# Two-layer trunk: modulated norms, attention, convolution and gated projections

A Trainium2 kernel in Tile, and a series of changes to it. Each change is traced through the code, then its result is given.

The kernel runs an even and an odd layer over 640 token columns, with sixteen feature tiles kept as high and low parts in `hpool`. `run_tiles` streams weight quarters through `load_raw` and `split_w` in `wpool`, and `proj_q` accumulates three matmuls per weight block in PSUM, while `run_pairs` projects further tiles in pairs from derived operands. Each finished projection goes to a job, and generators in `prep` and `attn` are advanced between projections, so normalisation, softmax and value products are interleaved with the matmuls. Gates, attention results and residuals pass through the DRAM tiles `gdram`, `ydram`, `x0dram` and `xdram`. Tile inserts the semaphores, and slots of one tag go to tiles in the order in which the code first writes them.

## The inputs

The reference program's inputs, by name, type and shape:

~~~text
x_prompt: float32 [1, 128, 2048]
x_sample: float32 [1, 512, 2048]
cache_a_k: float32 [1, 1, 2, 256, 128]
cache_a_v: float32 [1, 1, 2, 256, 128]
cache_c_k: float32 [1, 1, 2, 4, 256, 128]
cache_c_v: float32 [1, 1, 4, 256, 256]
cache_d_k: float32 [1, 1, 2, 256, 128]
cache_d_v: float32 [1, 1, 2, 256, 128]
c: float32 [1, 2048]
c_ctx: float32 [2048]
norm_g: float32 [2, 2048]
ada_w: float32 [2, 2048, 6144]
ada_b: float32 [2, 6144]
ev_w_in: float32 [1, 2048, 6656]
ev_w_out: float32 [1, 2048, 2048]
a_q_norm: float32 [1, 128]
a_k_norm: float32 [1, 128]
a_sink: float32 [1, 8]
b_conv: float32 [1, 3, 1024]
od_w_in: float32 [1, 2048, 6656]
od_w_out: float32 [1, 2048, 2048]
c_q_norm: float32 [1, 128]
c_k_norm: float32 [1, 128]
c_lambda: float32 [1, 4, 128]
c_out_norm: float32 [1, 256]
d_q_norm: float32 [1, 128]
d_k_norm: float32 [1, 128]
~~~

## The kernel

This version passes the check below. Parts that the changes do not touch are left out, as marked.

~~~python
import math
from contextlib import ExitStack
import ml_dtypes
import numpy as np
import concourse.bass as bass
import concourse.tile as tile
from concourse import mybir
from concourse._compat import with_exitstack
F32 = mybir.dt.float32
F32R = mybir.dt.float32r
BF16 = mybir.dt.bfloat16
AF = mybir.ActivationFunctionType
ALU = mybir.AluOpType
AX = mybir.AxisListType
PSUM = bass.MemoryType.PSUM
DRAM = bass.MemoryType.DRAM
P = 128
D = 2048
KT = D // P
NS = 512
NP = 128
NT = NS + NP
HALF = NT // 2
CTX = 256
EPS = 1e-6
DONE = object()
LAM_INIT = 0.8 - 0.6 * math.exp(-0.3 * 1)
SCALE = P ** -0.5
SPLIT = slice(NS, NT)
EV = {n: o for n, o in zip(("q", "k", "v", "g", "u", "b", "c", "h"),
                           (0, 1024, 1280, 1536, 2560, 3584, 4608, 5632))}
OD = {n: o for n, o in zip(("cq", "ck", "cv", "cg", "dq", "dk", "dv", "dg"),
                           (0, 1024, 2048, 3072, 4096, 5120, 5376, 5632))}
P_BUFS = 4
W_BUFS = 4
TRANS = [0, 3, 4, 5]
GRACE = 3
RAW_AHEAD = 5
SPLIT_AHEAD = 3
N_FILL0 = 12
FILL0 = 1.2
FILL1 = 1.0
FILL1_FROM = 16
@with_exitstack
def trunk_kernel(ctx: ExitStack, tc: tile.TileContext, I: dict, O: dict):
    nc = tc.nc
    V, A, PE, G = nc.vector, nc.scalar, nc.tensor, nc.gpsimd
    const = ctx.enter_context(tc.tile_pool(name="const", bufs=1))
    hpool = ctx.enter_context(tc.tile_pool(name="h", bufs=1))
    wpool = ctx.enter_context(tc.tile_pool(name="w", bufs=W_BUFS))
    small = ctx.enter_context(tc.tile_pool(name="small", bufs=4))
    dram = ctx.enter_context(tc.tile_pool(name="scratch", bufs=1, space=DRAM))
    pproj = ctx.enter_context(tc.tile_pool(name="pproj", bufs=1, space=PSUM))
    pS = ctx.enter_context(tc.tile_pool(name="pS", bufs=1, space=PSUM))
    pT = ctx.enter_context(tc.tile_pool(name="pT", bufs=2, space=PSUM))
    def psT():
        return pT.tile([P, 512], F32, tag="T", name="T")
    def load_rows(dst, name):
        nc.sync.dma_start(dst, I[name][0].partition_broadcast(P))
    pools = {}
    def open_pool(name):
        pools[name] = tc.tile_pool(name=name, bufs=1, reuse_waits="tile")
        pools["cur"] = pools[name].__enter__()
    def close(name):
        pools.pop(name).__exit__(None, None, None)
    ident = const.tile([P, P], F32, name="ident")
    half = const.tile([P, 8], F32, name="half")
    V.memset(half, -0.5)
    sT = const.tile([P, KT, 32], F32, name="sT")
    V.memset(sT, 0.0)
    vec = const.tile([P, 160], F32, name="vec")
    open_pool("start")
    sp = pre = pools["cur"]
    rows_a = wpool.tile([P, P], F32, tag="raw", name="rows_a")
    def x_load(b):
        src = I["x_sample"][0, b * P:(b + 1) * P, :] if b < 4 else I["x_prompt"][0]
        ts = []
        for g in range(2):
            ts.append(hpool.tile([P, 1024], F32, tag=f"h{15 - 2 * b - g}", name="xb"))
            (nc.scalar if b < 2 else nc.sync).dma_start(ts[g], src[:, g * 1024:(g + 1) * 1024])
        return ts
    nc.sync.dma_start(rows_a[0:16, :], I["c"].rearrange("b (k p) -> (b k) p", p=P))
    nc.sync.dma_start(rows_a[16:32, :], I["c_ctx"].rearrange("(k p) -> k p", p=P))
    nc.sync.dma_start(ident, I["k_ident"])
    nc.sync.dma_start(rows_a[32:64, :], I["norm_g"].rearrange("l (k p) -> (l k) p", p=P))
    nc.sync.dma_start(rows_a[64:112, :], I["ada_b"][0].rearrange("(k p) -> k p", p=P))
    xs = [x_load(b) for b in range(5)]
    rows_b = wpool.tile([P, P], F32, tag="raw", name="rows_b")
    nc.gpsimd.dma_start(rows_b[0:48, :], I["ada_b"][1].rearrange("(k p) -> k p", p=P))
    nc.gpsimd.dma_start(rows_b[48:72, :], I["b_conv"][0].rearrange("t (k p) -> (t k) p", p=P))
    nc.gpsimd.dma_start(rows_b[72:74, :], I["c_out_norm"].rearrange("b (k p) -> (b k) p", p=P))
    for i, n in enumerate(("a_q_norm", "c_q_norm", "d_q_norm")):
        nc.gpsimd.dma_start(rows_b[74 + i:75 + i, :], I[n])
    ada_t = [pre.tile([P, 4096], F32, name=f"ada{i}") for i in range(2)]
    ada_sb = pre.tile([P, 512], F32, name="ada_sb")
    h_t = [pre.tile([P, NT], F32, name=f"ht{i}") for i in range(2)]
    th = wpool.tile([32, P], F32, tag="raw", name="th")
    A.activation(th, rows_a[0:32, :], AF.Tanh, scale=0.5)
    V.scalar_tensor_tensor(out=rows_a[0:32, :], in0=th, scalar=1.0, in1=rows_a[0:32, :],
                           op0=ALU.add, op1=ALU.mult)
    t0 = psT()
    PE.transpose(t0[:, 0:112], rows_a[0:112, :], ident[0:112, 0:112])
    PE.transpose(t0[:, 128:205], rows_b[0:77, :], ident[0:77, 0:77])
    V.tensor_scalar(sT[:, :, 0:2], t0[:, 0:32].rearrange("p (c k) -> p k c", c=2), 0.5, None, ALU.mult)
# ... lines 105 to 109 left out
    ones = const.tile([P, 32], F32, name="ones")
    V.memset(ones, 1.0)
    mod = [const.tile([P, 48, 2], F32, name=f"mod{l}") for l in range(2)]
    gsc = [const.tile([P, KT, 2], F32, name=f"gsc{l}") for l in range(2)]
    hgt = [const.tile([P, KT, 2], F32, name=f"hgt{l}") for l in range(2)]
# ... lines 115 to 124 left out
    def ada_src(l, cb, kt, n):
        return I["ada_w"][l, kt * P:(kt + n) * P, cb * 512:(cb + 1) * 512].rearrange("(k p) n -> p k n", p=P)
    def add_bias(l, cb, red, h=0, n=4):
        fs = slice(cb * 4 + 2 * h, cb * 4 + 2 * h + n)
        V.tensor_tensor(mod[l][:, fs, :], red, ada_b[l][:, fs][:, :, None].to_broadcast([P, n, 2]), op=ALU.add)
    def ada_on_pe(l, cb, h=0, n=4, spare=()):
        acc, m, wd = psT(), 2 if spare else 32 // n, n * P
        order, ws = list(range(KT)), []
        if spare:
            for i, s in enumerate(spare):
                w = hpool.tile([P, m, wd], F32, tag=f"h{s}", name="adah")
# ... lines 136 to 154 left out
        red = small.tile([P, n, 2], F32, tag="red", name="red", bufs=2)
# ... lines 156 to 159 left out
    def ada_on_dve(blocks, tags, parts=1, tie=lambda: None):
        wt, wd = tags[2:5], 512 // parts
        bufs = 3 if wt[0] == wt[1] else 1
        for l, cb in blocks:
            ap = pools["cur"]
            acc = [ap.tile([P, 512], F32, tag=tags[c], name=f"acc{c}", bufs=1) for c in range(2)]
# ... lines 166 to 169 left out
            for i in range(KT * parts):
                kt, h = i % KT, i // KT
                w = ap.tile([P, wd], F32, tag=wt[i % 3], name="adaw", bufs=bufs)
# ... lines 173 to 187 left out
            sb = ap.tile([P, 256], F32, tag=tags[5], name="ada_sb2", bufs=3 if tags[5] == wt[0] else 1)
# ... lines 189 to 199 left out
    def need(l, n, fill):
        while (l, 8 + n // 4) not in ready:
            next(fill)
    def split(hi, lo, x):
        A.activation(hi, x, AF.Copy)
        V.tensor_sub(lo, x, hi)
    hs = {}
    def new_h(k):
        t = hpool.tile([P, 2, NT], F32R, tag=f"h{k}", name=f"h{k}")
        hs[k] = t[:, 0, :], t[:, 1, :]
        return hs[k]
    def load_raw(w_ap, col, qd, js=(0, 4), queue=None):
        raw = wpool.tile([P, js[1] - js[0], P], F32, tag="raw", name="raw")
        (queue or nc.sync).dma_start(raw, w_ap[(qd * 4 + js[0]) * P:(qd * 4 + js[1]) * P, col:col + P]
                          .rearrange("(k p) n -> p k n", p=P))
        return raw
    mark = [None]
    def split_w(raw):
        wh = wpool.tile(raw.shape, F32R, tag="wh", name="wh")
        wl = wpool.tile(raw.shape, F32R, tag="wl", name="wl")
        split(wh, wl, raw)
        mark[0] = wl[:, 0, 0:1]
        return wh, wl
    HV = ((0, slice(0, HALF)), (1, slice(HALF, NT)))
    def proj_q(pp, part, qd, pos, halves=HV, alone=False, js=(0, 4)):
        wh, wl = part
        for half_i, sl in halves:
            ps = pp[half_i][:, 0:HALF]
            for j in range(*js):
                hi, lo = hs[qd * 4 + j]
                i = j - js[0]
                PE.matmul(ps, wh[:, i, :], hi[:, sl], start=(j == js[0] if alone else (pos == 0 and j == 0)), stop=False)
                PE.matmul(ps, wh[:, i, :], lo[:, sl], start=False, stop=False)
                PE.matmul(ps, wl[:, i, :], hi[:, sl], start=False, stop=(j == js[1] - 1 if alone else (pos == 3 and j == 3)))
    def new_pp(i):
        if i == 2:
            t = pS.tile([P, 1024], F32, tag="S", name="Sp")
            return t[:, 0:512], t[:, 512:1024]
        return tuple(pproj.tile([P, 512], F32, tag=f"p{h}{i}", name=f"p{h}") for h in "ab")
    prep, attn = [], []
    def advance(queue, n):
        for g in queue[:n]:
            if next(g, DONE) is DONE:
                queue.remove(g)
    def drain(queue):
        while queue:
            advance(queue, 1)
    credit, pace = [0.0], [0.0]
    def slot(fill=None, rate=0.0, steps=1.0):
        advance(prep, len(prep))
        pace[0] += steps
        while pace[0] >= 1.0:
            advance(attn, 1)
            pace[0] -= 1.0
        credit[0] += rate
        while credit[0] >= 1.0:
            next(fill, None)
            credit[0] -= 1.0
    def run_tiles(jobs, w_ap, make_h, fill=None, rate=0.0, ahead=None, order=(0, 1, 2, 3), before=None,
                  last=None, by_half=False, trans=[], grace=0, cut=None, summed=None, led=None, fill_from=0, lead_in=None, steps=lambda i: 1.0):
        if trans:
            lp = tc.tile_pool(name="lead", bufs=1, side="right")
            lead_pool = lp.__enter__()
            sums = {n: lead_pool.tile([P, NT], F32, name=f"sum{n}") for n in trans}
            held = [n for n in range(2 + len(trans)) if n not in trans]
            leads = [n for m in range(len(held) + 1) for n in trans[m:m + 1] + held[m:m + 1]]
            leads += trans[len(held) + 1:]
        else:
            leads, held, lp = list(range(min(3, len(jobs)) if make_h else 0)), [], None
        lead = len(leads)
        pps = {n: (sums[n][:, 0:HALF], sums[n][:, HALF:NT]) if n in trans
               else new_pp(1 + held.index(n) if trans else n) for n in leads}
        units = [(pos, qd, js) for pos, qd in enumerate(order) for js in (cut if cut and pos in (0, 3) else [(0, 4)])]
        for ui, (pos, qd, js) in enumerate(units if leads else ()):
            queue = nc.gpsimd if trans and ui else None
            raws = {n: load_raw(w_ap, jobs[n][0], qd, js, queue) for n in leads[:W_BUFS]}
            if ui == 0 and lead_in:
                lead_in()
            parts = {n: split_w(raws[n]) for n in raws}
            for hv in [HV[:1], HV[1:]] if by_half and pos == 0 else [HV]:
                for k in range(4 * qd + js[0], 4 * qd + js[1]):
                    make_h(k, hv) if by_half else make_h(k)
                for n in leads:
                    if ahead and n == leads[1] and ui + 1 < len(units):
                        ahead(*units[ui + 1][1:])
                    if n not in parts:
                        parts[n] = split_w(load_raw(w_ap, jobs[n][0], qd, js, nc.gpsimd if trans else None))
                    if n in trans:
                        pp = new_pp(0)
                        proj_q(pp, parts[n], qd, pos, alone=True, js=js)
                        for i, sl in HV:
                            if ui == 0:
                                A.copy(pps[n][i], pp[i][:, 0:HALF])
                            else:
                                V.tensor_add(pps[n][i], pps[n][i], pp[i][:, 0:HALF])
                        if summed:
                            summed(ui, n, pps[n])
                    else:
                        proj_q(pps[n], parts[n], qd, pos, hv, js=js)
                    advance(attn, 1)
        if led:
            led()
        quarters = [(col, qd) for col, _ in jobs[lead:] for qd in range(4)]
        raws, parts = {}, {}
        def run_ahead(t):
            for i in range(len(raws), min(t + RAW_AHEAD, len(quarters))):
                raws[i] = load_raw(w_ap, *quarters[i])
                j = len(parts)
                if j < t + SPLIT_AHEAD and j <= i:
                    parts[j] = split_w(raws[j])
            for j in range(len(parts), min(t + SPLIT_AHEAD, len(quarters))):
                parts[j] = split_w(raws[j])
        def begin(fn, pp):
            g = fn(pp)
# ... lines 314 to 370 left out
    def run_pairs(cols, w_ap, mov, room, begin, part, done, tail):
        ap = pools["cur"]
        W8 = KT // 2
        def load8(tag, col, k0, bufs):
            t = ap.tile([P, W8, P], F32, tag=tag, name=tag, bufs=bufs)
            nc.sync.dma_start(t, w_ap[k0 * P:(k0 + W8) * P, col:col + P].rearrange("(k p) n -> p k n", p=P))
            return t
# ... lines 378 to 386 left out
        def halves(t):
            return [t[:, 0:4, :], t[:, 4:8, :]]
        def operand(p, name):
# ... lines 390 to 392 left out
            if name == "N5":
                x = st8["x"] = ap.tile([P, W8, P], F32, tag="sx", name="sx", bufs=1)
# ... lines 395 to 397 left out
            if name == "P6":
                V.tensor_add(st8["x"], st8["x"], a("A11"))
                f = st8["f"] = ap.tile([P, W8, P], F32, tag="sf", name="sf", bufs=1)
# ... lines 401 to 410 left out
        MOV = {"Q1": "B11", "Q2": "B21", "N5": "T1", "P6": "T2", "P7": "T3", "P4": "T4", "Q3": "B22"}
# ... lines 412 to 414 left out
        def ahead(s):
            while len(parts) < min(s + SPLIT_AHEAD, 2 * len(seq)):
                i = len(parts)
                if i % 2 == 0:
                    ops[i // 2] = operand(*seq[i // 2])
                parts[i] = split_w(ops[i // 2][i % 2])
# ... lines 421 to 453 left out
        for i, (p, name) in enumerate(seq):
            ps, rows_ = pproj.tile([P, 512], F32, tag=f"p{'ab'[i % 2]}{i // 2 % 2}", name="pq")[:, 0:HALF], mov[MOV[name]]
# ... lines 456 to 477 left out
    def stage(ap, pp):
        s = ap.tile([P, NT], F32, tag="stg", name="stg", bufs=2)
# ... lines 480 to 482 left out
    def to_rows(src, sample):
        t = psT()
        for i, b in enumerate(range(4) if sample else (4,)):
            PE.transpose(t[:, i * P:(i + 1) * P], src(b), ident)
        return t if sample else t[:, 0:P]
    def cols_of(t):
        return lambda b: t[:, b * P:(b + 1) * P]
    def gate(ap, pp, dst):
        t = ap.tile([P, NT], F32, tag="stg", name="gt_t", bufs=2)
        for i, sl in HV:
            A.activation(t[:, sl], pp[i][:, 0:HALF], AF.Tanh, scale=0.5)
            V.scalar_tensor_tensor(out=dst[:, sl], in0=t[:, sl], scalar=1.0, in1=pp[i][:, 0:HALF],
                                   op0=ALU.add, op1=ALU.mult)
    def k_gen(ap, pp, tag, src, gain, new_out):
        raw = ap.tile([P, 2, P], F32, tag="ctxk", name="ctxk", bufs=1)
        nc.sync.dma_start(raw, src.rearrange("(c p) d -> p c d", p=P))
        x = stage(ap, pp)
        yield
        ss = small.tile([P, 5], F32, tag="ss", name="ss")
        kg = ap.tile([P, 5, P], F32, tag="rp", name="kg", bufs=3)
        junk = ap.tile([P, P * st["sets"]], F32, tag="junk", name="junk", bufs=1)[:, 0:P]
        for sample in (True, False):
            t = to_rows(cols_of(x), sample)
            for i, b in enumerate(range(4) if sample else (4,)):
                A.activation(junk, t[:, i * P:(i + 1) * P], AF.Square, accum_out=ss[:, b:b + 1])
            if sample:
                V.tensor_mul(kg[:, 0:4, :], t.rearrange("p (b f) -> p b f", b=4),
# ... lines 510 to 512 left out
        r = small.tile([P, 5], F32, tag="r", name="r")
        V.tensor_scalar(ss, ss, 1.0 / P, EPS, ALU.mult, ALU.add)
        G.tensor_tensor(r, ss, half[:, 0:5], op=ALU.pow)
        V.tensor_mul(kg, kg, r[:, :, None].to_broadcast([P, 5, P]))
        nc.gpsimd.dma_start(new_out, kg[:, 4, :])
        m1 = ap.tile([P, 4, P], F32, tag="rp", name="m1", bufs=3)
        m2 = ap.tile([P, 4, P], F32, tag="rp", name="m2", bufs=3)
# ... lines 520 to 530 left out
        hi, lo = (ap.tile([P, 896], F32R, tag=tag + t, name=tag + t) for t in "hl")
# ... lines 532 to 540 left out
    def q_gen(ap, pp, tag, gain, then=None, wait=True):
        x = ap.tile([P, NT], F32, tag="stg", name="qx", bufs=2)
        sq = ap.tile([P, NT], F32, tag="stg", name="qsq", bufs=2)
# ... lines 544 to 546 left out
        sw = ap.tile([P, NS], F32, tag="rp", name="qsw", bufs=3)
# ... lines 548 to 550 left out
        m = ap.tile([P, NS], F32, tag="rp", name="qm", bufs=3)
# ... lines 552 to 558 left out
        sb = ap.tile([96, 256], F32, tag="qs", name="qs", bufs=1)
        A.copy(sb, ss[0:96, 0:256])
        if wait:
            yield
# ... lines 563 to 565 left out
        u = small.tile([P, 6], F32, tag="ss", name="u")
        V.tensor_scalar(u.rearrange("p (j g) -> p j g", j=2),
                        t[:, 0:192].rearrange("p (j g x) -> p j g x", j=2, g=3)[:, :, :, 0], P * EPS, None, ALU.add)
        while len(attn) >= st["sets"]:
            advance(attn, 1)
        r6 = small.tile([P, 6], F32, tag="r" + tag, name="r" + tag, bufs=2)
        G.tensor_tensor(r6, u, half[:, 0:6], op=ALU.pow)
        r = [r6[:, c:c + 1] for c in (0, 3, 1, 4, 5)]
        hi, lo = (ap.tile([P, NT], F32R, tag=tag + t, name=tag + t, bufs=st["sets"]) for t in "hl")
        split(hi[:, 0:NS], lo[:, 0:NS], m)
        split(hi[:, SPLIT], lo[:, SPLIT], x[:, SPLIT])
        st[tag] = (hi, lo, r)
        if then:
            attn.append(then())
    def ctx_v(ap, src, hi, lo, w):
        raw = ap.tile([P, 2, w], F32, tag="ctxv", name="ctxv", bufs=1)
        nc.sync.dma_start(raw, src.rearrange("(c p) d -> p c d", p=P))
        split(hi[:, 0:2, :], lo[:, 0:2, :], raw)
    def v_gen(ap, pp, src, new_out, w=P, j=0, then=None):
        x = stage(ap, pp)
        yield
        if j == 0:
            drain(attn)
            st["v"] = tuple(ap.tile([P, 7, w], F32R, tag=t, name=t) for t in ("vh", "vl"))
            ctx_v(ap, src, *st["v"], w)
# ... lines 591 to 595 left out
        vp = ap.tile([P, P], F32, tag="vp", name="vp", bufs=1)
# ... lines 597 to 601 left out
    def soft(ap, width, s, n, rsc, nsink=None, sink=None):
        nm = small.tile([P, 1], F32, tag="nm", name="nm")
# ... lines 604 to 608 left out
        p = ap.tile([P, width], F32, tag="P", name="p", bufs=P_BUFS)
        l = small.tile([P, 1], F32, tag="l", name="l")
        A.activation(p[:, 0:n], s, AF.Exp, scale=rsc, bias=nm, accum_out=l)
        if sink is not None:
            es = small.tile([P, 1], F32, tag="es", name="es")
            A.activation(es, sink, AF.Exp, bias=nm)
            V.tensor_add(l, l, es)
        rl = small.tile([P, 1], F32, tag="rl", name="rl")
        V.reciprocal(rl, l)
        return p, rl, l
    def pt_group(ap, pieces):
# ... lines 620 to 623 left out
        hi = ap.tile([P, 512], F32R, tag="pth", name="pth", bufs=2)
        lo = ap.tile([P, 512], F32R, tag="ptl", name="ptl", bufs=2)
        split(hi[:, 0:n], lo[:, 0:n], t[:, 0:n])
        return hi, lo
    def scores(q, blk, k, segs, masks=()):
        s = pS.tile([P, 1024], F32, tag="S", name="S")
# ... lines 630 to 639 left out
    PROMPT_SEGS = [(0, CTX + NS - P, 2 * P)]
    DENSE_SEGS = [(128, 0, 384), (512, 384, 384)]
# ... lines 642 to 658 left out
        def plan(u):
            return blk_plan(u, banded)
# ... lines 661 to 678 left out
        def score(u, j):
            segs, masks, lo, hi, _ = plan(u)
            q = qs[j]
            s = scores(q, u, k, segs, masks)
            p, rl, _ = soft(ap, width, s[:, lo:hi], hi - lo, q[2][u], *sinks[j])
            V.tensor_scalar(p[:, 0:hi - lo], p[:, 0:hi - lo], rl, None, ALU.mult)
            ps.setdefault(u, []).append(p)
# ... lines 686 to 701 left out
    CS = ((0, slice(0, HALF), slice(0, HALF), 0),
          (1, slice(HALF, NS), slice(0, NS - HALF), 0),
          (1, slice(NS, NT), slice(NS - HALF, HALF), 1))
    TOKS = ((slice(0, NS), 0), (SPLIT, 1))
    band = const.tile([P, 3, P], BF16, name="band")
    mask_lo, mask_hi, identb = (band[:, i, :] for i in range(3))
    tables = const.tile([P, 1536], F32, name="tables")
    cosR, sinR = (tables[:, o:o + 256].rearrange("p (b f) -> p b f", f=32) for o in (0, 256))
    cosT, sinT = tables[:, 512:1024], tables[:, 1024:1536]
    gain_rows = const.tile([P, 3, P], F32, name="gain_rows")
    gains = {n: vec[:, 154 + i:155 + i] for i, n in enumerate(("a_q_norm", "c_q_norm", "d_q_norm"))}
    gains.update({n: gain_rows[:, i, :] for i, n in enumerate(("a_k_norm", "c_k_norm", "d_k_norm"))})
    sink = const.tile([P, 8], F32, name="sink")
    nsink = const.tile([P, 8], F32, name="nsink")
    nlam = const.tile([P, 1], F32, name="nlam")
# ... lines 717 to 720 left out
    ydram = [dram.tile([P, NT], F32, name=f"yd{k}") for k in range(KT)]
    x0dram = [dram.tile([P, 4 * NT + 1], F32, name=f"x0d{g}") for g in range(4)]
    xdram, hdram, gdram = ([dram.tile([P, NT], F32, name=f"{n}{k}") for k in range(KT)] for n in ("xd", "hd", "gd"))
    y = [None] * KT
    st = {"sets": 1}
    def save_y(*ks):
        for k in ks:
            nc.gpsimd.dma_start(ydram[k], y[k])
    def y_maker(tags, width, held=()):
        def make(k):
# ... lines 731 to 733 left out
            else:
                t = pools["cur"].tile([P, width], F32, tag=tags[k % len(tags)], name="yin", bufs=4 // len(tags))[:, 0:NT]
# ... lines 736 to 739 left out
    xTm = [sp.tile([P, 4 * NT + 1], F32, name=f"xT{g}") for g in range(4)]
    xT = [t[:, 0:4 * NT].rearrange("p (j t) -> p j t", j=4) for t in xTm]
    rx = sp.tile([P, 5], F32, name="rx")
    rows = tables[:, 0:NT]
    def x_block(b, ts):
        s4 = small.tile([P, 2], F32, tag="s4", name="s4")
        for g in range(4):
# ... lines 747 to 752 left out
            if g % 2 == 0:
                junk = pS.tile([P, 1024], F32, tag="S", name="sqj")
                A.activation(junk, ts[g // 2], AF.Square, accum_out=s4[:, g // 2:g // 2 + 1])
        ss = small.tile([P, 1], F32, tag="nm", name="ssx")
# ... lines 757 to 759 left out
    def x_rows(bs):
# ... lines 761 to 763 left out
        A.copy(rows[:, bs[0] * P:(bs[-1] + 1) * P], t[:, 0:len(bs) * P])
    def ada_group(g, js):
        for cb in (4 + g, g):
            ada_on_pe(0, cb, js[0] // 2, js[1] - js[0], range(8, 16) if cb == 5 else ())
# ... lines 768 to 778 left out
    def h0_maker(k):
# ... lines 780 to 789 left out
        if k == KT - 1:
            nc.sync.dma_start(tables, I["k_tables"])
            V.tensor_scalar(nsink, sink, -1.0, None, ALU.mult)
    def keep(ui, n, pp):
        g = {(4, 0): 0, (4, 4): 1, (5, 0): 2, (5, 4): 3}.get((ui, n))
        if g is not None:
            V.tensor_copy(xTm[g][:, 4 * NT:], pp[1][:, 0:1])
            nc.gpsimd.dma_start(x0dram[g], xTm[g])
    def even_start():
        close("start")
        open_pool("even")
    def k_job(tag, src, gain, new_out):
        return lambda pp: k_gen(pools["cur"], pp, tag, src, gains[gain], new_out)
    def v_job(src, new_out, *a):
        return lambda pp: v_gen(pools["cur"], pp, src, new_out, *a)
    def q_job(tag, gain, then=None):
        return lambda pp: q_gen(pools["cur"], pp, tag, gains[gain], then)
    def y_pair(i):
        t = pools["cur"].tile([P, 2, NT], F32, tag="y", name="y", bufs=3 - st["sets"])
        y[i], y[i + 1] = t[:, 0, :], t[:, 1, :]
        return t
    gated = {}
    def gate_job(i):
        def f(pp):
            if i - i % 2 not in gated:
                gated[i - i % 2] = y_pair(i - i % 2)
            gate(pools["cur"], pp, y[i])
        return f
# ... lines 818 to 830 left out
            def done():
                if i in gated:
                    save_y(i, i + 1)
# ... lines 834 to 836 left out
    def late_gate_job(i, load=False):
        def f(pp):
            ap = pools["cur"]
            if i < 8 and not load:
                drain(attn)
            if load and i % 2 == 0:
                y_pair(i)
                for k in (i, i + 1):
                    nc.sync.dma_start(y[k], ydram[k])
            t = ap.tile([P, NT], F32, tag="stg", name="gt_t", bufs=2)
            g = ap.tile([P, NT], F32, tag="rp", name="gg", bufs=3)
            for j, sl in HV:
                A.activation(t[:, sl], pp[j][:, 0:HALF], AF.Tanh, scale=0.5)
                V.scalar_tensor_tensor(out=g[:, sl], in0=t[:, sl], scalar=1.0, in1=pp[j][:, 0:HALF],
                                       op0=ALU.add, op1=ALU.mult)
            V.tensor_mul(y[i], y[i], g)
            save_y(i)
        return f
    def u_job(pp):
        st["u"] = stage(pools["cur"], pp)
    def c_job(i):
        def f(pp):
            ap = pools["cur"]
            z = ap.tile([P, 644], F32, tag="z", name="z", bufs=1)
            for c in (0, 513, 514, 643):
                V.memset(z[:, c:c + 1], 0.0)
            u = st["u"]
            V.tensor_mul(z[:, 1:1 + HALF], pp[0][:, 0:HALF], u[:, 0:HALF])
            V.tensor_mul(z[:, 1 + HALF:1 + NS], pp[1][:, 0:NS - HALF], u[:, HALF:NS])
            V.tensor_mul(z[:, 515:643], pp[1][:, NS - HALF:HALF], u[:, SPLIT])
            t = ap.tile([P, 642], F32, tag="rp", name="cv", bufs=3)
            V.tensor_scalar(t, z[:, 0:642], conv_w[:, 0, i:i + 1], None, ALU.mult)
            for j in (1, 2):
                V.scalar_tensor_tensor(out=t, in0=z[:, j:j + 642], scalar=conv_w[:, j, i:i + 1], in1=t,
                                       op0=ALU.mult, op1=ALU.add)
            st["cv"] = t
        return f
    def b_job(i):
        def f(pp):
            if i % 2 == 0:
                y_pair(8 + i)
            t, d = st["cv"], y[8 + i]
            V.tensor_mul(d[:, 0:HALF], pp[0][:, 0:HALF], t[:, 0:HALF])
            V.tensor_mul(d[:, HALF:NS], pp[1][:, 0:NS - HALF], t[:, HALF:NS])
            V.tensor_mul(d[:, SPLIT], pp[1][:, NS - HALF:HALF], t[:, 514:642])
        return f
    jobs = []
    def b_tiles(i):
        for n, fn in (("u", u_job), ("c", c_job(i)), ("b", b_job(i)), ("h", late_gate_job(8 + i))):
            jobs.append((EV[n] + i * P, fn))
# ... lines 887 to 905 left out
    N_SINGLE = (4, 6)
    room = [tables[:, i * HALF:(i + 1) * HALF] for i in range(4)]
    W_OUT = [I["ev_w_out"][0], I["od_w_out"][0]]
    T, t1 = [], []
    def big(tag, shape=(P, NT), dtype=F32, bufs=1):
        n = 6 * HALF if tag[0] == "T" else 8 * P
        return pools["cur"].tile([P, n], dtype, tag=tag, name=tag, bufs=bufs)
    def forms(src):
        f = None
        def load(j):
            ts = [big("w8", bufs=4)[:, 0:NT] for _ in range(2)]
            for i in range(2):
                nc.sync.dma_start(ts[i], src[j + 8 * i])
            return ts
        T.clear()
        t1.clear()
        nxt = load(0)
        for j in range(8):
            (ya, yb), nxt = nxt, (load(j + 1) if j < 7 else None)
            b11, b12, b21, b22 = ya[:, 0:HALF], ya[:, HALF:NT], yb[:, 0:HALF], yb[:, HALF:NT]
            x = big("sx")[:, 0:3 * HALF]
            if f is None:
                f = big("sf")
            d = room[j] if j < 4 else f[:, (j - 4) * HALF:(j - 3) * HALF] if j < 7 else b11
            x2, x3, x4 = (x[:, i * HALF:(i + 1) * HALF] for i in range(3))
            V.tensor_sub(x3, b12, b22)
            V.tensor_sub(x2, b11, x3)
            V.tensor_sub(x4, b21, x2)
            V.tensor_sub(d, b11, b12)
            t = big(f"T{j}", dtype=F32R).rearrange("p (s n) -> p s n", s=2)
            split(t[:, 0, :], t[:, 1, :], x)
            T.append(t)
            t1.append(d)
            yield
    def res_load(l, n):
        st["xr", n] = pools["cur"].tile([P, NT], F32, tag="xr", name="xr", bufs=3)
        nc.sync.dma_start(st["xr", n], xdram[n] if l else x0dram[n // 4][:, n % 4 * NT:(n % 4 + 1) * NT])
# ... lines 943 to 947 left out
    def late_yin(k):
        t = pools["cur"].tile([P, NT], F32, tag="xr", name="yin", bufs=3)
        nc.sync.dma_start(t, ydram[k])
        split(*new_h(k), t)
    def half_of(k0, i):
        sl = HV[i][1]
        return lambda j: (hs[k0 + j][0][:, sl], hs[k0 + j][1][:, sl])
    def form_of(i):
        return lambda j: (T[j][:, 0, i * HALF:(i + 1) * HALF], T[j][:, 1, i * HALF:(i + 1) * HALF])
    def project(w, cols, n0, maker, job, begin, part, done, tail, **kw):
# ... lines 958 to 990 left out
        drain(prep)
    def project_out(l, maker, finish, last, tail, **kw):
        n0 = N_SINGLE[l]
        def job(n):
            def f(pp):
                res_load(l, n)
                for i in range(2):
                    res_sum(l, n, pp[i], CS[:1] if i == 0 else CS[1:])
                yield
                finish(n)
            return f
        def later(n):
            yield
            finish(n)
        def begin(p):
            for t in range(2):
                res_load(l, n0 + 2 * p + t)
        def part(p, t, h, src):
            res_sum(l, n0 + 2 * p + t, src, CS[1:] if h else CS[:1])
        seen = set()
        def done(p, t, h, src):
            n = n0 + 2 * p + t
            part(p, t, h, src)
            if n >= KT - 2:
                last(t, h)
            elif n in seen:
                prep.append(later(n))
            seen.add(n)
        project(W_OUT[l], [n * P for n in range(KT)], n0, maker, job, begin, part, done, tail, **kw)
    make_y0 = y_maker(("q0h", "q0l", "q1h", "q1l"), NT)
    def y0_maker(k):
        if k < 4:
            return make_y0(k)
        if k == 8:
            close("even")
            open_pool("mid")
            st["acc"] = pools["cur"].tile([P, NT], F32, name="acc")
            st["sq"] = pools["cur"].tile([P, NT], F32, name="sq")
# ... lines 1029 to 1036 left out
    def x1_done(n):
        nc.gpsimd.dma_start(xdram[n], st["xr", n])
        squares(n)
# ... lines 1040 to 1048 left out
    def norm_half(n, h):
# ... lines 1050 to 1054 left out
        ss = small.tile([P, 3], F32, tag="ss", name="ss1")
        r = small.tile([P, 3], F32, tag="r", name="r1")
# ... lines 1057 to 1072 left out
    BACK = (0, 1, 2, 3, 8, 9, 10, 11, 4, 5, 6, 7, 12, 13)
    def x1_tail(name):
        for i in (range(0, 4) if name == "P6" else range(4, 6)):
            x1_back(BACK[i], big("w8", bufs=4) if i < 4 else big("sx" if i == 4 else "sf"))
    def x1_back(k, t, i=0):
        x1[k] = t[:, i * NT:(i + 1) * NT]
        nc.sync.dma_start(x1[k], xdram[k])
# ... lines 1080 to 1105 left out
    def odd_start():
        ap = pools["cur"]
        lam4 = ap.tile([P, 4, P], F32, tag="rp", name="lam4", bufs=3)
        nc.sync.dma_start(lam4, I["c_lambda"][0].rearrange("a d -> (a d)").partition_broadcast(P)
                          .rearrange("p (a d) -> p a d", a=4))
        lp = ap.tile([P, 2, P], F32, tag="rp", name="lp", bufs=3)
        V.tensor_mul(lp, lam4[:, 0:4:2, :], lam4[:, 1:4:2, :])
        ls = small.tile([P, 2], F32, tag="ls", name="ls", bufs=1)
        V.tensor_reduce(ls, lp, axis=AX.X, op=ALU.add)
        le = small.tile([P, 2], F32, tag="le", name="le", bufs=1)
        A.activation(le, ls, AF.Exp)
        V.tensor_sub(nlam, le[:, 1:2], le[:, 0:1])
        V.tensor_scalar(nlam, nlam, -LAM_INIT, None, ALU.add)
        con = ap.tile([P, 2 * P], F32, name="con")
        st["con"] = con
        nc.sync.dma_start(con, I["c_out_norm"][0].partition_broadcast(P))
        V.tensor_scalar(con, con, 1.0 - LAM_INIT, None, ALU.mult)
    def diff_then(h):
        def then():
            return diff_gen(pools["cur"], h, st["v"], [(st[f"k{m}"], st[f"q{m}"]) for m in range(2)])
        return then
    def diff_gen(ap, h, v, kq):
        gt = gates_back(2 * h)
        t = y_pair(2 * h) if gt is None else gt
        ps, pts, ons, rls = {}, {}, {}, {}
        maps = []
        def score(u, m):
            segs, masks, lo, hi, _ = blk_plan(u, False)
            n = hi - lo
            k, q = kq[m]
            s = scores(q, u, k, segs)
            maps.append(soft(ap, 768, s[:, lo:hi], n, q[2][u]))
            if m == 0:
                return
            pp, rr, ll = zip(*maps)
            maps.clear()
            w = small.tile([P, 1], F32, tag="w", name="w")
            V.scalar_tensor_tensor(out=w, in0=ll[0], scalar=nlam, in1=rr[1], op0=ALU.mult, op1=ALU.mult)
            V.scalar_tensor_tensor(out=pp[0][:, 0:n], in0=pp[1][:, 0:n], scalar=w, in1=pp[0][:, 0:n],
                                   op0=ALU.mult, op1=ALU.add)
            ps[u], rls[u] = pp[0], rr[0]
# ... lines 1147 to 1150 left out
        def weigh(u):
# ... lines 1152 to 1159 left out
            on = ap.tile([P, 256], F32, tag="on", name="on", bufs=2)
            V.tensor_scalar(on, o, rls[u], None, ALU.mult)
            ssq = small.tile([P, 1], F32, tag="ssq", name="ssq")
            junk = ap.tile([P, 256], F32, tag="junk", name="junk")
            A.activation(junk, on, AF.Square, accum_out=ssq)
            V.tensor_scalar(ssq, ssq, 1.0 / 256, EPS, ALU.mult, ALU.add)
            rn = small.tile([P, 1], F32, tag="rn", name="rn")
            G.tensor_tensor(rn, ssq, half[:, 0:1], op=ALU.pow)
            V.scalar_tensor_tensor(out=on, in0=on, scalar=rn, in1=st["con"], op0=ALU.mult, op1=ALU.mult)
            ons[u] = on
        def out(u):
            x = psT()
            for j in range(2):
                PE.transpose(x[:, j * P:(j + 1) * P], ons[u][:, j * P:(j + 1) * P], ident)
            d, x = t[:, :, u * P:(u + 1) * P], x[:, 0:256].rearrange("p (j q) -> p j q", j=2)
            if gt is None:
                A.copy(d, x)
            else:
                V.tensor_mul(d, x, d)
        for u in range(7):
            if u >= 2:
                out(u - 2)
# ... lines 1182 to 1191 left out
            if u < 6:
                yield
        save_y(2 * h, 2 * h + 1)
    FRONT = [i for i in range(KT) if i not in (4, 5)]
    N_FRONT = 6
    def gate_out(n):
        g = pools["cur"].tile([P, NT], F32, tag="xr", name="g", bufs=3)
        return lambda t, sl, src: (
            A.activation(st[t][:, sl], src, AF.Tanh, scale=0.5),
            V.scalar_tensor_tensor(out=g[:, sl], in0=st[t][:, sl], scalar=1.0, in1=src, op0=ALU.add, op1=ALU.mult),
            nc.gpsimd.dma_start(gdram[FRONT[n]], g) if (n in half_done) else half_done.add(n))
    half_done, outs = set(), {}
    def front_job(n):
        def f(pp):
            put = gate_out(n)
            for i, sl in HV:
                put(("sq", "acc")[i], sl, pp[i][:, 0:HALF])
        return f
    def front_begin(p):
        for t in range(2):
            outs[t] = gate_out(N_FRONT + 2 * p + t)
    def front_done(p, t, h, src):
        outs[t](("sq", "acc")[t], HV[h][1], src)
    def front_tail(name):
        if name == "P6":
            for g in range(3):
                t, ks = big("w8", bufs=4), range(3 * g, min(3 * g + 3, 8))
                for i, k in enumerate(ks):
                    nc.sync.dma_start(t[:, i * HALF:(i + 1) * HALF], hdram[k][:, HALF:NT])
                for i, k in enumerate(ks):
                    hi, lo = hs[k]
                    split(hi[:, HALF:NT], lo[:, HALF:NT], t[:, i * HALF:(i + 1) * HALF])
    project(I["od_w_in"][0], [(OD["cg"] + i * P) if i < 8 else OD["dg"] + (i - 8) * P for i in FRONT], N_FRONT, h1_maker,
            front_job, front_begin, None, front_done, front_tail, by_half=True)
    nc.sync.dma_start(tables, I["k_tables"])
    close("mid")
    open_pool("odd")
    odd_start()
    def gates_back(i):
        if i not in FRONT:
            return None
        t = y_pair(i)
        for j in range(2):
            nc.sync.dma_start(t[:, j, :], gdram[i + j])
        return t
    def very_late_gate(i):
        def f(pp):
            ap = pools["cur"]
            ti, t, g = (ap.tile([P, NT], F32, tag=tag, name=n, bufs=b)
                        for tag, n, b in (("rp", "yg", 3), ("stg", "gt_t", 2), ("rp", "gg", 3)))
            nc.sync.dma_start(ti, ydram[i])
            for j, sl in HV:
                A.activation(t[:, sl], pp[j][:, 0:HALF], AF.Tanh, scale=0.5)
                V.scalar_tensor_tensor(out=g[:, sl], in0=t[:, sl], scalar=1.0, in1=pp[j][:, 0:HALF],
                                       op0=ALU.add, op1=ALU.mult)
            V.tensor_mul(g, ti, g)
            nc.gpsimd.dma_start(ydram[i], g)
        return f
    gated.clear()
    st["sets"] = 2
    jobs = []
    for n in range(4):
        kv, h = n // 2, 2 * n
        then = pair_then(768, f"k{kv}", 8 + h, False, gated)
        jobs.append((OD["dq"] + h * P, q_job("q0", "d_q_norm")))
        jobs.append((OD["dq"] + (h + 1) * P, q_job("q1", "d_q_norm", then if n % 2 else None)))
        if n % 2 == 0:
            jobs.append((OD["dk"] + kv * P, k_job(f"k{kv}", I["cache_d_k"][0, 0, kv], "d_k_norm", O["new_d_k"][0, 0, kv])))
            jobs.append((OD["dv"] + kv * P, v_job(I["cache_d_v"][0, 0, kv], O["new_d_v"][0, 0, kv], P, 0, then)))
    for h in range(4):
        for m in range(2):
            jobs.append((OD["cq"] + (m * 4 + h) * P, q_job(f"q{m}", "c_q_norm")))
        for m in range(2):
            jobs.append((OD["ck"] + (m * 4 + h) * P,
                         k_job(f"k{m}", I["cache_c_k"][0, 0, m, h], "c_k_norm", O["new_c_k"][0, 0, m, h])))
        for j in range(2):
            jobs.append((OD["cv"] + h * 256 + j * P,
                         v_job(I["cache_c_v"][0, 0, h], O["new_c_v"][0, 0, h][:, j * P:(j + 1) * P], 256, j,
                               diff_then(h) if j else None)))
    brisk = {len(jobs), len(jobs) + 1}
    for i in (4, 5):
        jobs.append((OD["cg"] + i * P, very_late_gate(i)))
    run_tiles(jobs, I["od_w_in"][0], None, fill1, FILL1, fill_from=FILL1_FROM,
              steps=lambda i: 1.5 if i in brisk else 1.0)
    drain(prep)
    drain(attn)
    def y1_maker(k):
        if k == 12:
            for _ in fill1:
                pass
            drain(attn)
            close("odd")
            open_pool("fin")
            attn.append(forms(ydram))
        if k % 8 >= 4:
            late_yin(k)
        else:
            t = pools["cur"].tile([P, 768], F32, tag="P", name="yin", bufs=P_BUFS)[:, 0:NT]
            nc.sync.dma_start(t, ydram[k])
            split(*new_h(k), t)
    def rows_out(n):
        xr = st["xr", n]
        ot = pools["cur"].tile([P, 5, P], F32, tag="ot", name="ot", bufs=2)
        A.copy(ot[:, 0:4, :], to_rows(cols_of(xr), True).rearrange("p (b f) -> p b f", b=4))
        A.copy(ot[:, 4, :], to_rows(cols_of(xr), False))
        nc.gpsimd.dma_start(O["y_sample"][0, :, n * P:(n + 1) * P].rearrange("(b p) d -> p b d", p=P), ot[:, 0:4, :])
        nc.gpsimd.dma_start(O["y_prompt"][0, :, n * P:(n + 1) * P], ot[:, 4, :])
    def rows_later(n):
        yield
        rows_out(n)
    def rows_last(t, h):
# ... lines 1303 to 1307 left out
        if h == 0:
            st["ot"] = pools["cur"].tile([P, 5, P], F32, tag="ot", name="ot", bufs=2)
        xr, ot, tr, bs = st["xr", n], st["ot"], psT(), (2, 3, 4) if h else (0, 1)
        for i, b in enumerate(bs):
            PE.transpose(tr[:, i * P:(i + 1) * P], xr[:, b * P:(b + 1) * P], ident)
        A.copy(ot[:, bs[0]:bs[0] + 2, :], tr[:, 0:2 * P].rearrange("p (b f) -> p b f", b=2))
        nc.sync.dma_start(O["y_sample"][0, bs[0] * P:(bs[0] + 2) * P, n * P:(n + 1) * P]
                          .rearrange("(b p) d -> p b d", p=P), ot[:, bs[0]:bs[0] + 2, :])
        if h:
            V.tensor_copy(ot[:, 4, :], tr[:, 2 * P:3 * P])
            nc.scalar.dma_start(O["y_prompt"][0, :, n * P:(n + 1) * P], ot[:, 4, :])
    project_out(1, y1_maker, rows_out, rows_last, lambda name: None, order=(0, 2, 3, 1))
    close("fin")
_INS = ["x_prompt", "x_sample", "cache_a_k", "cache_a_v", "cache_c_k", "cache_c_v", "cache_d_k", "cache_d_v",
        "c", "c_ctx", "norm_g", "ada_w", "ada_b", "ev_w_in", "ev_w_out", "a_q_norm", "a_k_norm", "a_sink",
        "b_conv", "od_w_in", "od_w_out", "c_q_norm", "c_k_norm", "c_lambda", "c_out_norm", "d_q_norm", "d_k_norm"]
_OUTS = {"y_prompt": (1, 128, 2048), "y_sample": (1, 512, 2048),
         "new_a_k": (1, 1, 2, 128, 128), "new_a_v": (1, 1, 2, 128, 128),
# ... lines 1326 to 1331 left out
    def rows(a):
        return np.ascontiguousarray(a.astype(np.float32).reshape(4, P, 2, 32).transpose(1, 0, 2, 3).reshape(P, 256))
    def cols(a, sign):
        a = a.astype(np.float32)
        return np.ascontiguousarray(np.stack([sign * a, a], axis=2).reshape(NS, P).T)
# ... lines 1337 to 1341 left out
def kernel(**inputs):
# ... lines 1343 to 1348 left out
    for name, a in data.items():
        arrays[f"in_{name}"] = a
        I[name] = nc.dram_tensor(f"in_{name}", a.shape, mybir.dt.from_np(a.dtype), kind="ExternalInput").ap()
    for name, shape in _OUTS.items():
        O[name] = nc.dram_tensor(f"out_{name}", shape, F32, kind="ExternalOutput").ap()
# ... lines 1354 to 1358 left out
~~~

## The check

Each version is built for the chip and then run in the instruction-level simulator with its race detector on. The run must end, and the outputs must be finite and agree with the reference within bounds. A version can fail by a data race (a PSUM bank conflict among them), a semaphore race, a deadlock, NaN or inf, wrong values, a read of memory that it has not written, or a refusal by the build. The simulator fills memory that was never written with NaN and refuses most reads of bytes that still belong to an earlier tile. Tile gives a tile its slot at its first write; tiles of one tag take their slots in the order in which the code first writes them, while other ready work may be reordered; a deadlock over slots is found when the kernel is built.

## Change 1, to the kernel above

~~~diff
--- before.py
+++ after.py
@@ -1192,7 +1192,7 @@
             if u < 6:
                 yield
         save_y(2 * h, 2 * h + 1)
-    FRONT = [i for i in range(KT) if i not in (4, 5)]
+    FRONT = list(range(KT))
     N_FRONT = 6
     def gate_out(n):
         g = pools["cur"].tile([P, NT], F32, tag="xr", name="g", bufs=3)
@@ -1228,8 +1228,6 @@
     open_pool("odd")
     odd_start()
     def gates_back(i):
-        if i not in FRONT:
-            return None
         t = y_pair(i)
         for j in range(2):
             nc.sync.dma_start(t[:, j, :], gdram[i + j])
~~~

The change makes FRONT cover all sixteen gate tiles and removes the None return from gates_back. Two things are to be checked: whether project's single and paired tiles write gdram for every entry of FRONT, and whether ydram[4] and ydram[5] are multiplied by their gate exactly once between diff_gen and very_late_gate.

`FRONT` now has 16 entries with `N_FRONT = 6`, so six columns are single and ten form five pairs. `front_begin` calls `gate_out(N_FRONT + 2 * p + t)`, whose largest argument is 6 + 8 + 1 = 15, and `project_out(1, ...)` also hands `project` 16 columns with six singles. `gate_out` stores to `gdram[FRONT[n]]` when the second half of `n` arrives, so all sixteen gates are written once. This place holds.

For head 2, `gates_back(4)` now loads `gdram[4]` and `gdram[5]`. `gt` is then not None, `out` runs `V.tensor_mul(d, x, d)`, and `save_y(2 * h, 2 * h + 1)` stores gated tiles. The `drain(attn)` in `v_gen` for head 3, `j == 0`, finishes that generator if it still runs, two jobs ahead of the first `very_late_gate`.

`for i in (4, 5)` still appends `very_late_gate(i)`. It reloads `ydram[i]`, forms the same (tanh + 1) times projection, multiplies and stores. Tiles 4 and 5 hold the attention times the gate squared. The output projection sums over all sixteen tiles, so `y_prompt` and `y_sample` are wrong; the `new_*` caches are written from projections that do not read these two tiles.

Verdict: it gives wrong values.

Result: the version gave wrong values.

~~~text
output 0 (1, 128, 2048): relative error 7.933e-01 (under 2e-2 is asked for); farthest at (0, 56, 1437): -25.397789001464844 for -7.037409782409668
output 1 (1, 512, 2048): relative error 5.029e-01 (under 2e-2 is asked for); farthest at (0, 411, 19): -25.433837890625 for 0.07750296592712402
output 2 (1, 1, 2, 128, 128): relative error 5.542e-07 (under 2e-2 is asked for); farthest at (0, 0, 0, 56, 58): -0.6642768979072571 for -0.6642795205116272
output 3 (1, 1, 2, 128, 128): relative error 5.694e-07 (under 2e-2 is asked for); farthest at (0, 0, 0, 31, 14): 2.215258836746216 for 2.215261936187744
output 4 (1, 1, 2, 4, 128, 128): relative error 6.964e-07 (under 2e-2 is asked for); farthest at (0, 0, 0, 1, 43, 21): -0.05929972976446152 for -0.05930330604314804
[cut]
~~~

## Change 2, to the kernel above

~~~diff
--- before.py
+++ after.py
@@ -271,8 +271,7 @@
                else new_pp(1 + held.index(n) if trans else n) for n in leads}
         units = [(pos, qd, js) for pos, qd in enumerate(order) for js in (cut if cut and pos in (0, 3) else [(0, 4)])]
         for ui, (pos, qd, js) in enumerate(units if leads else ()):
-            queue = nc.gpsimd if trans and ui else None
-            raws = {n: load_raw(w_ap, jobs[n][0], qd, js, queue) for n in leads[:W_BUFS]}
+            raws = {n: load_raw(w_ap, jobs[n][0], qd, js) for n in leads[:W_BUFS]}
             if ui == 0 and lead_in:
                 lead_in()
             parts = {n: split_w(raws[n]) for n in raws}
@@ -283,7 +282,7 @@
                     if ahead and n == leads[1] and ui + 1 < len(units):
                         ahead(*units[ui + 1][1:])
                     if n not in parts:
-                        parts[n] = split_w(load_raw(w_ap, jobs[n][0], qd, js, nc.gpsimd if trans else None))
+                        parts[n] = split_w(load_raw(w_ap, jobs[n][0], qd, js))
                     if n in trans:
                         pp = new_pp(0)
                         proj_q(pp, parts[n], qd, pos, alone=True, js=js)
@@ -500,7 +499,7 @@
         yield
         ss = small.tile([P, 5], F32, tag="ss", name="ss")
         kg = ap.tile([P, 5, P], F32, tag="rp", name="kg", bufs=3)
-        junk = ap.tile([P, P * st["sets"]], F32, tag="junk", name="junk", bufs=1)[:, 0:P]
+        junk = ap.tile([P, P], F32, tag="junk", name="junk", bufs=1)
         for sample in (True, False):
             t = to_rows(cols_of(x), sample)
             for i, b in enumerate(range(4) if sample else (4,)):
~~~

The change issues every lead weight load of run_tiles from the sync queue and makes k_gen's junk tile [P, P] whatever st["sets"] is. Two things are to be checked: whether no load_raw waiting on the sync queue for a raw slot holds back a transfer its release needs, and whether the junk slot in the odd pool holds both k_gen's and diff_gen's tiles.

Without `trans`, `queue` was None and `(queue or nc.sync)` already chose sync, so only the call with `trans` moves. With `TRANS = [0, 3, 4, 5]`, `held` is [1, 2] and `leads` is [0, 1, 3, 2, 4, 5]. A unit loads four raw tiles into four slots, splits them, then loads leads 4 and 5 one at a time.

The Trainium skill's page "DMA: Bandwidth & Descriptors" says that a semaphore wait is made on the issuing sequencer, so a waiting load holds back what follows it on sync. Each load that moves reuses the slot of the raw tile four earlier. That tile's two readers in `split` stand earlier in the code, as do its own load and the `proj_q` matmuls that free the `wh` and `wl` slots they write. The release needs nothing behind the load.

`k_gen` writes 128 columns of `junk`, 512 bytes; `diff_gen` writes 256, 1024 bytes. One tag's slot is sized to its largest tile, so both fit. Each uses its `junk` straight after allocating it and keeps only `accum_out`, so one slot passes between them.

Verdict: it passes the check.

Result: the version passed the check.

## Change 3, to the kernel above

~~~diff
--- before.py
+++ after.py
@@ -47,7 +47,7 @@
     V, A, PE, G = nc.vector, nc.scalar, nc.tensor, nc.gpsimd
     const = ctx.enter_context(tc.tile_pool(name="const", bufs=1))
     hpool = ctx.enter_context(tc.tile_pool(name="h", bufs=1))
-    wpool = ctx.enter_context(tc.tile_pool(name="w", bufs=W_BUFS))
+    wpool = ctx.enter_context(tc.tile_pool(name="w", bufs=3))
     small = ctx.enter_context(tc.tile_pool(name="small", bufs=4))
     dram = ctx.enter_context(tc.tile_pool(name="scratch", bufs=1, space=DRAM))
     pproj = ctx.enter_context(tc.tile_pool(name="pproj", bufs=1, space=PSUM))
@@ -256,7 +256,7 @@
             next(fill, None)
             credit[0] -= 1.0
     def run_tiles(jobs, w_ap, make_h, fill=None, rate=0.0, ahead=None, order=(0, 1, 2, 3), before=None,
-                  last=None, by_half=False, trans=[], grace=0, cut=None, summed=None, led=None, fill_from=0, lead_in=None, steps=lambda i: 1.0):
+                  last=None, by_half=False, trans=[], grace=0, cut=None, summed=None, led=None, fill_from=0, lead_in=None, steps=lambda i: 1.0, lead_steps=(1, 1, 1, 1)):
         if trans:
             lp = tc.tile_pool(name="lead", bufs=1, side="right")
             lead_pool = lp.__enter__()
~~~

The change gives wpool three buffers per tag while W_BUFS stays four, and adds an unused lead_steps parameter to run_tiles. Two things are to be checked: whether the raw loads for leads[:W_BUFS] can all get slots as earlier raw tiles are split, and whether the wh and wl tiles of those leads can all get slots as proj_q releases earlier ones.

`load_raw` and `split_w` pass no `bufs=`, so `raw`, `wh` and `wl` now have three slots each. Without `trans` there are at most three leads. With `TRANS = [0, 3, 4, 5]`, `leads` is [0, 1, 3, 2, 4, 5] and `leads[:W_BUFS]` loads four. Leads 0, 1 and 3 take the slots and lead 2's load waits. Lead 0's tile is freed by its two readers in `split`, which need that tile and a `wh` and `wl` slot, not lead 2's load. Tile may place this ready work first, so the load gets its slot. In `run_tiles`, `run_ahead` keeps at most three raw tiles unsplit (t+2, t+3, t+4), and `rows_a`, `rows_b` and `th` are three.

Lead 2's split needs the `wh` and `wl` slots of lead 0, freed by lead 0's `proj_q`. Those matmuls read lead 0's weights and `hs`, whose tiles come from `hpool`, and write the PSUM tiles of `new_pp(0)`, whose earlier tiles are released by an earlier lead's copy or add. `make_h`, which fills `hs`, stands behind lead 2's split in the code, but neither it nor these matmuls need lead 2's weights, so Tile can place both as ready work while that split waits for its slots. Leads 4 and 5 are split after earlier `proj_q` calls. `SPLIT_AHEAD = 3` asks for three pairs. No line reads `lead_steps`.

Verdict: it passes the check.

Result: the version passed the check.
